# A change to a kernel

A Trainium2 kernel in raw Bass. Each change is traced through the code before it is run; then its result is given, and at the end why.

## The inputs

From the reference program:

~~~python
D_MODEL = 1024
BATCH = 1
SEQ = 512
DEPTH = 2
DEC_BATCH = 1
DEC_SEQ = 32
PAST_LEN = 256
CHUNK = 64
Q_BLOCK = 128
N_HEADS = 8
HEAD_DIM = 64
V_DIM = 2 * HEAD_DIM
ATTN_QK = N_HEADS * HEAD_DIM
ATTN_V = N_HEADS * V_DIM
D_LRU = D_MODEL
LRU_BLOCKS = 16
LRU_BW = D_LRU // LRU_BLOCKS
CONV_W = 4
LRU_C = 8.0
D_FF = 4 * D_MODEL
EPS = 1e-6
NEG = -1e30
IN_SIZES = (ATTN_QK, ATTN_QK, ATTN_QK, ATTN_QK, ATTN_V, D_LRU, D_LRU, D_MODEL, D_MODEL)
D_IN = 4 * ATTN_QK + ATTN_V + 2 * D_LRU + 2 * D_MODEL
kernel_name = "hybrid_diffattn_rglru_streaming_step"
_drawn_inputs = setup_inputs
def setup_inputs(seed: int = 0) -> dict:
    key = jax.random.key(seed)
    ks = jax.random.split(key, 32)
    f32 = jnp.float32
    nrm = lambda k, s, sc: jax.random.normal(k, s, f32) * sc
    gain = lambda k, s: 1.0 + 0.05 * jax.random.normal(k, s, f32)
    u = jax.random.uniform(ks[20], (DEPTH, D_LRU), f32, 0.9, 0.999)
    a_base = u ** (1.0 / LRU_C)
    lru_lambda = jnp.log(a_base) - jnp.log1p(-a_base)
    return {
        'x_prompt': nrm(ks[0], (BATCH, SEQ, D_MODEL), 1.0),
        'x_sample': nrm(ks[1], (DEC_BATCH, DEC_SEQ, D_MODEL), 1.0),
        'cache_k': nrm(ks[2], (DEPTH, DEC_BATCH, PAST_LEN, 2 * N_HEADS, HEAD_DIM), 1.0),
        'cache_v': nrm(ks[3], (DEPTH, DEC_BATCH, PAST_LEN, N_HEADS, V_DIM), 1.0),
        'state_conv': nrm(ks[4], (DEPTH, DEC_BATCH, CONV_W - 1, D_LRU), 1.0),
        'state_lru': nrm(ks[5], (DEPTH, DEC_BATCH, D_LRU), 0.5),
        'w_in': nrm(ks[6], (DEPTH, D_MODEL, D_IN), D_MODEL ** -0.5),
        'lambda_q1': nrm(ks[7], (DEPTH, HEAD_DIM), 0.1),
        'lambda_k1': nrm(ks[8], (DEPTH, HEAD_DIM), 0.1),
        'lambda_q2': nrm(ks[9], (DEPTH, HEAD_DIM), 0.1),
        'lambda_k2': nrm(ks[10], (DEPTH, HEAD_DIM), 0.1),
        'g_sub': gain(ks[11], (DEPTH, V_DIM)),
        'conv_w': nrm(ks[12], (DEPTH, CONV_W, D_LRU), CONV_W ** -0.5),
        'conv_b': nrm(ks[13], (DEPTH, D_LRU), 0.01),
        'w_rg': nrm(ks[14], (DEPTH, LRU_BLOCKS, LRU_BW, LRU_BW), LRU_BW ** -0.5),
        'b_rg': nrm(ks[15], (DEPTH, D_LRU), 0.01),
        'w_ig': nrm(ks[16], (DEPTH, LRU_BLOCKS, LRU_BW, LRU_BW), LRU_BW ** -0.5),
        'b_ig': nrm(ks[17], (DEPTH, D_LRU), 0.01),
        'lru_lambda': lru_lambda,
        'w_branch_attn': nrm(ks[18], (DEPTH, ATTN_V, D_MODEL), ATTN_V ** -0.5),
        'w_branch_lru': nrm(ks[19], (DEPTH, D_LRU, D_MODEL), D_LRU ** -0.5),
        'w_out': nrm(ks[21], (DEPTH, D_MODEL, D_MODEL), D_MODEL ** -0.5),
        'w_up': nrm(ks[22], (DEPTH, D_MODEL, D_FF), D_MODEL ** -0.5),
        'w_down': nrm(ks[23], (DEPTH, D_FF, D_MODEL), D_FF ** -0.5),
        'g_mix_pre': gain(ks[24], (DEPTH, D_MODEL)),
        'g_mix_post': gain(ks[25], (DEPTH, D_MODEL)),
        'g_mlp_pre': gain(ks[26], (DEPTH, D_MODEL)),
        'g_mlp_post': gain(ks[27], (DEPTH, D_MODEL)),
    }
def setup_inputs(seed=0):
    import zlib
    import numpy as np
    out = dict(_drawn_inputs(seed))
    spreads = {}
    factors = {'lambda_q2': 3.328, 'b_rg': 29.665, 'b_ig': 8.0}
    for name, (base, spread) in spreads.items():
        noise = np.random.default_rng([zlib.crc32(name.encode()), seed]).standard_normal(out[name].shape)
        drawn = base * np.exp(spread * noise) if base else spread * noise
        out[name] = __import__('jax').numpy.asarray(drawn.astype(out[name].dtype))
    for name, factor in factors.items():
        out[name] = (out[name] * factor).astype(out[name].dtype)
    return out
~~~

## The kernel

This version passes the check below. Parts that the changes do not touch are left out, as marked.

~~~python
import math
from contextlib import ExitStack
import concourse.bass as bass
from concourse import mybir
P = 128
ALU = mybir.AluOpType
ACT = mybir.ActivationFunctionType
F32 = mybir.dt.float32
F32R = mybir.dt.float32r
EPS = 1e-6
NHEAD = 8
HD = 64
# ... lines 13 to 15 left out
KT = 8
NS = 32
NP_ = 512
NT = NS + NP_
HT = NT // 2
# ... lines 21 to 31 left out
HW = (288, 256)
HC = (slice(0, 288), slice(288, 544))
# ... lines 34 to 40 left out
def need(eng, sem, value, first=False):
    if first or isinstance(value, int) and value <= 0:
        return
    eng.wait_ge(sem, value)
class TileNo:
    def __init__(self, value, slot, hi=None, held=None, deep=False, apart=0):
        self.value, self.slot, self.deep, self.apart = value, slot, deep, apart
        self.hi = (slot if deep else slot % 2) if hi is None else hi
        self.held = (0 if deep else value - 1) if held is None else held
# ... lines 50 to 55 left out
def hybrid_encoder(nc, A, out):
    DEPTH = A["w_in"].shape[0]
    with ExitStack() as ctx:
        base = (nc.sbuf_base + 31) // 32 * 32
        arena = {}
        def at(name, shape, dt, offset):
            size = 4
            for s in shape[1:]:
                size *= s
            assert offset + size <= nc.sbuf_usable_end, (name, offset + size)
            arena[name] = (offset, size)
            return nc.alloc_sbuf_tensor_at(name, shape, dt, offset=offset)
# ... lines 68 to 78 left out
        def sem(name):
            return ctx.enter_context(nc.semaphore(name))
        TILE = NT * 4
        X = sb("X", [P, KT, NT])
# ... lines 83 to 85 left out
        W_HI_AT = room(2 * KT * P * 4)
        S_AT = room(14592)
        w_hi = at("w_hi", [P, 5, KT, P], F32R, W_HI_AT)
# ... lines 89 to 94 left out
        gs = sb("gs", [P, 2])
        neg_lam = sb("neg_lam", [P, 2])
        eps_col = sb("eps_col", [P, 1])
        warm = sb("warm", [P, 1])
        rs_tok = sb("rs_tok", [P, 5])
        mx = sb("mx", [P, 2, 4])
        neg_mx = sb("neg_mx", [P, 2, 4])
        lsum = sb("lsum", [P, 2, 4])
        rl = sb("rl", [P, 2, 4])
        rl2 = sb("rl2", [P, 2, 2])
        rs = sb("rs", [P, NT])
        last = sb("last", [P, 2, 8, KT])
# ... lines 107 to 114 stand in the diff
        O = at("O", [P, KT, NT], F32, BIG)
        o_lo = at("o_lo", [P, KT, NT], F32R, BIG)
        h_sample = at("h_sample", [P, KT, 2, NS], F32R, BIG + 7 * TILE)
        L = at("L", [P, KT, NT], F32, BIG + KT * TILE)
        l_lo = at("l_lo", [P, KT, NT], F32R, BIG + KT * TILE)
        GA = at("GA", [P, KT, NT], F32, BIG + 2 * KT * TILE)
        m_lo = at("m_lo", [P, KT, NT], F32R, BIG + 2 * KT * TILE)
# ... lines 122 to 129 stand in the diff
        pk_hi = at("pk_hi", [P, 2, PAST], F32R, V_AT + 10240)
        pk_lo = at("pk_lo", [P, 2, PAST], F32R, V_AT + 12288)
        pv_hi = at("pv_hi", [P, 2, 2 * VD], F32R, V_AT + 14336)
        pv_lo = at("pv_lo", [P, 2, 2 * VD], F32R, V_AT + 16384)
        o_hi = at("o_hi", [P, KT, NT], F32R, V_AT)
        Y = at("Y", [P, KT, NT], F32, V_AT)
        s1 = at("s1", [P, 1792], F32, S_AT)
        s2 = at("s2", [P, 1024], F32, S_AT + 7168)
        pt_lo = at("pt_lo", [P, 1024], F32R, S_AT + 10496)
        stage = at("stage", [P, 2, 5, P], F32, S_AT + 4096)
        sq_o = at("sq_o", [P, NT], F32, S_AT + 9216)
        rr_end = at("rr_end", [P, NT], F32, S_AT + 9216 + TILE)
        R_AT = room(7 * 552 * 4)
# ... lines 143 to 150 left out
        acc_x = at("acc_x", [P, NT], F32, R_AT)
        acc_y = at("acc_y", [P, NT], F32, R_AT + 4576)
        sq = at("sq", [P, 2, NT], F32, R_AT + 4576 + TILE)
        rn = at("rn", [P, NT], F32, R_AT + 4576 + 3 * TILE)
        r2q = at("r2q", [P, NT], F32, R_AT + 4576 + 4 * TILE)
        x_in = at("x_in", [P, 5, KT * P], F32, BIG)
        rows = at("rows", [32, KT * P], F32, BIG + 5 * 4096)
        lq = at("lq", [P, 2, 4, HD], F32, BIG + 6 * 4096)
        lprod = at("lprod", [P, HD], F32, BIG + 7 * 4096)
        lsc = at("lsc", [P, 8, KT * 2], F32, BIG + 7 * 4096 + 256)
        gain_row = at("gain_row", [KT, P], F32, BIG + 7 * 4096 + 1024)
        y_out = at("y_out", [P, 5, 2, 512], F32, BIG)
        last_t = at("last_t", [P, P], F32, BIG + 5 * 4096)
        PJ = ctx.enter_context(nc.psum_tensor("PJ", [P, 2, 2, 512], F32))
        PX = ctx.enter_context(nc.psum_tensor("PX", [P, 4, 512], F32))
        w_landed = [sem(f"w_landed{i}") for i in range(WR + 1)]
        w_hi_ready, w_lo_ready, tile_done, evacuated = map(sem, ("w_hi_ready", "w_lo_ready", "tile_done", "evacuated"))
        x_landed = [sem(f"x_landed{g}") for g in range(5)]
        par_landed, lam_landed, gain_landed, gain_turned, gain_ready = map(sem, ("par_landed", "lam_landed", "gain_landed", "gain_turned", "gain_ready"))
        small_landed, x_in_act, x_in_dve = map(sem, ("small_landed", "x_in_act", "x_in_dve"))
        const_step, ident_ready = sem("const_step"), sem("ident_ready")
        lambda_chain, param_chain = sem("lambda_chain"), sem("param_chain")
        x_turned, par_turned, par_step, lam_step, lam_act = map(
            sem, ("x_turned", "par_turned", "par_step", "lam_step", "lam_act"))
        h_sample_ready = sem("h_sample_ready")
        h_hi_ready, h_lo_ready, x_squared, x_summed, x_ssq, x_rs = map(
            sem, ("h_hi_ready", "h_lo_ready", "x_squared", "x_summed", "x_ssq", "x_rs"))
        y_squared, y_summed, y_ssq, y_rs, y_scaled, x_new = map(
            sem, ("y_squared", "y_summed", "y_ssq", "y_rs", "y_scaled", "x_new"))
        half_done, half_evacuated, first_halves_out, xsq_ready, xsq_added = map(
            sem, ("half_done", "half_evacuated", "first_halves_out", "xsq_ready", "xsq_added"))
        rs_turned, rs_tok_ready = sem("rs_turned"), sem("rs_tok_ready")
        rs_tok_own, v_sample_low = sem("rs_tok_own"), sem("v_sample_low")
        qk_hi_ready, qk_lo_ready, k_turned, k_staged = map(sem, ("qk_hi_ready", "qk_lo_ready", "k_turned", "k_staged"))
        v_bank_done, v_hi_ready, v_lo_ready = sem("v_bank_done"), sem("v_hi_ready"), sem("v_lo_ready")
        stored = [sem("stored0"), sem("stored1")]
        v_stored = sem("v_stored")
        past_landed, past_turned, pk_hi_ready, pk_lo_ready, pv_hi_ready, pv_lo_ready = map(
            sem, ("past_landed", "past_turned", "pk_hi_ready", "pk_lo_ready", "pv_hi_ready", "pv_lo_ready"))
        bias_ready, scores_done, biased, max_ready, exp_done, norm_step, p_ready = map(
            sem, ("bias_ready", "scores_done", "biased", "max_ready", "exp_done", "norm_step", "p_ready"))
        p_turned, pt_hi_ready, pt_lo_ready, pv_done, o_placed = map(
            sem, ("p_turned", "pt_hi_ready", "pt_lo_ready", "pv_done", "o_placed"))
        o_squared, o_ssq, o_rs, o_normed, o_hi_ready, o_lo_ready = map(
            sem, ("o_squared", "o_ssq", "o_rs", "o_normed", "o_hi_ready", "o_lo_ready"))
        wg_zero, wg_landed, hist_ready, conv_first, conv_step, gates_done, lru_act, lru_step = map(
            sem, ("wg_zero", "wg_landed", "hist_ready", "conv_first", "conv_step", "gates_done", "lru_act", "lru_step"))
        gelu_done, ga_done, gb_done, l_hi_ready, l_lo_ready, b_scaled, m_hi_ready, m_lo_ready = map(
# ... lines 199 to 204 stand in the diff
        def own_wait(eng):
            eng.nop(nofuse=True)
        def out_bank(grp, half):
            if grp in (1, 2):
                return PX[:, 2, :] if (grp, half) == (1, 0) else PJ[:, 1, 0, :] if (grp, half) == (1, 1) else PX[:, 3 * half, :]
            if grp == 3:
                return PX[:, 1, :] if half == 0 else PJ[:, 1, 1, :]
            return PJ[:, 0, half, :]
        def raw(n):
            return first_raw[:] if n.slot == WR else w_raw[:, n.slot, :, :]
        def low(n):
            return first_lo if n.slot == WR else w_lo[:, n.slot, :, :]
        def mixer_tile(l, first, r, j):
            return TileNo(TL * l + first + 4 * r + j, j, deep=True, apart=2 * l + 1)
        def pair_tile(l, p, i):
# ... lines 220 to 224 left out
            hi = 2 if i == 5 else (i + p + (i > 5)) % 2
            return TileNo(n, i % WR, hi, n - (2 if i in (5, 6, 7) else 1), apart=2 * l + 1)
# ... lines 227 to 232 left out
        def mlp_tile(l, c, later, j):
            n = TL * l + (T_MLP + 32 * c) + later + j
            if isinstance(n, int) and n == TL * l + T_MLP:
                return TileNo(n, WR, WR, 0, deep=True, apart=2 * l + 1)
            return TileNo(n, j, deep=True, apart=2 * l + 2)
        def trio_bank(j, h):
            return PJ[:, j, h, 0:HW[h]] if j < 2 else PX[:, 2 + h, 0:HW[h]]
# ... lines 240 to 247 left out
        def halves(t):
            return t.rearrange("p (a b) -> p a b", a=2)
        def cols(g):
            return slice(0, P) if g == 0 else slice(NS + P * (g - 1), NS + P * g)
# ... lines 252 to 264 left out
        def turned_block(t, i, kt):
            qs = Q_ORDER[UNITS[t][0]]
            w, n = (NS, 3) if qs == 0 else (P, qs)
            return slice(w * (n * i + kt), w * (n * i + kt) + w)
        def wide_pt(p, u, lo):
            if u == 1:
                flat = (pt_lo if lo else pt_hi)[:]
            else:
                flat = (l_lo if lo else m_lo)[:, 2 * p:2 * p + 2, :].rearrange("p a b -> p (a b)")[:, 0:1024]
            return flat.rearrange("p (k c) -> p k c", k=4)
        def narrow_pt(lo):
            return (pt_lo if lo else pt_hi)[:, 0:768].rearrange("p (u c) -> p u c", u=2)
        def sample_pt(lo):
            return (pt_lo if lo else pt_hi)[:, 768:768 + 6 * NS]
        def pt_part(p, t, lo):
            qi, heads = UNITS[t]
            qs = Q_ORDER[qi]
            if qs == 0:
                return sample_pt(lo)
            if qs < 3:
                return narrow_pt(lo)[:, :, 0:P] if qs == 1 else narrow_pt(lo)[:, :, P:3 * P]
# ... lines 286 to 297 left out
        def proj(n):
            return PJ[:, n.slot % 2, :, 0:HT]
# ... lines 300 to 320 left out
        def _(sp):
# ... lines 322 to 326 left out
            def load(n, source):
                sp.wait_ge(tile_done, n.value - WR + 1)
# ... lines 329 to 381 left out
        def _(pool):
# ... lines 383 to 401 left out
            def load_gate_weights(l, p):
# ... lines 403 to 405 left out
                own_wait(pool)
# ... lines 407 to 411 left out
            def load_past(l, p):
# ... lines 413 to 421 left out
                own_wait(pool)
# ... lines 423 to 430 left out
            def add_squares(l, h):
                def add(k, by):
                    pool.tensor_tensor(Y[:, k:k + 2, HC[h]], Y[:, k:k + 2, HC[h]], Y[:, by:by + 2, HC[h]], ALU.add).then_inc(xsq_added, 1)
# ... lines 434 to 440 left out
            def sample_copies(l):
                pool.wait_ge(tile_done, TL * l + 1)
                pool.tensor_copy(h_sample[:, :, 0, :], h_hi[:, :, 0:NS])
                pool.tensor_copy(h_sample[:, :, 1, :], h_lo[:, :, 0:NS]).then_inc(h_sample_ready, 1)
            def store_k(l, p, m):
# ... lines 446 to 448 left out
                own_wait(pool)
# ... lines 450 to 452 left out
            def store_v(l, p):
                n = TL * l + 12 * p
                pool.wait_ge(evacuated, n + 5)
                own_wait(pool)
                pool.dma_start(out["prompt_v"][l, 0].rearrange("(g t) h d -> t g (h d)", t=P)[:, :, 256 * p:256 * p + 256],
                               v_rows_at(p)).then_inc(v_stored, 16)
                pool.wait_ge(evacuated, n + 6)
                own_wait(pool)
                pool.dma_start(out["sample_v"][l, 0].rearrange("t h d -> t (h d)")[:, 256 * p:256 * p + 256], v_sample_at(p)).then_inc(v_stored, 16)
            for l in range(DEPTH):
                for p in range(4):
# ... lines 464 to 470 left out
                    for i in range(4):
                        pool.wait_ge(qk_hi_ready, 4 * g + i + 1)
                        pool.tensor_tensor(qk_lo[:, i, :], T[:, i % 2, :], qk_hi[:, i, :].bitcast(F32), ALU.subtract).then_inc(qk_lo_ready, 1)
# ... lines 474 to 483 left out
                with pool.Fori(0, KT) as i:
                    pool.wait_ge(m_hi_ready, KT * l + i + 1)
                    own_wait(pool)
                    pool.tensor_tensor(m_lo[:, i, :], GB[:, i, :], m_hi[:, i, :].bitcast(F32), ALU.subtract).then_inc(m_lo_ready, 1)
                for c in range(2):
                    with pool.Fori(0, 4) as r:
                        for j in range(4):
                            i = 4 * r + j
                            pool.wait_ge(u_hi_ready, 32 * l + 16 * c + i + 1)
                            own_wait(pool)
                            pool.tensor_tensor(u_lo[:, i, :], T[:, j % 2, :], u_hi[:, i, :].bitcast(F32), ALU.subtract).then_inc(u_lo_ready, 1)
# ... lines 495 to 505 left out
        def _(pe):
# ... lines 507 to 511 left out
            def tile_in(n):
                pe.wait_ge(w_lo_ready, n.value + 1)
            def gemm(n, src, k0, buf, free, first=True, end=True, ks=range(KT), waits=None):
                if ks[0] == 0:
                    tile_in(n)
                    need(pe, evacuated, free)
                for k in ks:
                    if waits is not None:
                        pe.wait_ge(waits[0], waits[1] + k)
                    w = (w_hi[:, n.hi, k, :], low(n)[:, k, :])
                    for a, b in ((0, 0), (0, 1), (1, 0)):
                        for half in range(2):
                            mm = pe.matmul(PJ[:, buf, half, 0:HT], w[a], src[b][:, k0 + k, HT * half:HT * half + HT],
# ... lines 525 to 530 stand in the diff
                    w = (w_hi[:, n.hi, k, :], low(n)[:, k, :])
                    for a, b in ((0, 0), (0, 1), (1, 0)):
                        mm = pe.matmul(o, w[a], src[b][:, k0 + k, HC[h]], start=first and k == 0 and a + b == 0, stop=end and k == KT - 1 and a == 1)
                return mm
            def half_sum(bank, src, start=True, stop=True):
                return pe.matmul(PX[:, bank, 0:src.shape[-1]], ones[:], src, start=start, stop=stop)
            def x_sums(l, h, ks, added, start=True, stop=True):
                pe.wait_ge(xsq_added, 5 * l + 3 * h + added)
                for k in ks:
                    mm = half_sum(h, Y[:, k, HC[h]], start and k == ks[0], stop and k == ks[-1])
                if stop:
                    mm.then_inc(x_ssq, 1)
            def y_half_sum(l, s, h):
                pe.wait_ge(y_summed, sums(l, s) + ((7, 9) if s == 0 else (7, 8))[h])
                half_sum(h, acc_y[:, HC[h]]).then_inc(y_ssq, 1)
# ... lines 546 to 562 left out
            def trio(S, tiles):
                l = S // 2
                n, n1, n2 = tiles
                for h in range(2):
                    for k in range(KT):
                        if h == 0 and k == 0:
                            tile_in(n)
                            if S > 0:
                                pe.wait_ge(evacuated, n.value - 1)
                        pe.wait_ge(h_lo_ready, 16 * S + 8 * h + k + 1)
                        mm = half_gemm(n, H, 0, trio_bank(0, h), h, (k,))
                        if h == 1 and k == KT - 1:
                            mm.then_inc(tile_done, 1)
                        if k == 0 and S > 0:
                            if h == 0:
                                tile_in(n1)
                                pe.wait_ge(half_evacuated, 3 * ((S - 1) // 2) + (2 if S % 2 else 3))
                            else:
                                pe.wait_ge(evacuated, n.value)
                        elif k == 0 and h == 0:
                            tile_in(n1)
                        mm = half_gemm(n1, H, 0, trio_bank(1, h), h, (k,))
                        if k == KT - 1:
                            mm.then_inc(tile_done if h == 1 else half_trio, 1)
                        if h == 0 and k == 4:
                            tile_in(n2)
# ... lines 589 to 592 left out
                        if h == 1 or k >= 4:
                            mm = half_gemm(n2, H, 0, trio_bank(2, h), h, later)
                        if h == 1 and k == KT - 1:
                            mm.then_inc(tile_done, 1)
# ... lines 597 to 608 left out
            def fourth(S, n):
# ... lines 610 to 614 left out
                pe.wait_ge(evacuated, n.value - 1)
                half_gemm(n, H, 0, trio_bank(1, 1), 1, range(KT)).then_inc(tile_done, 1)
# ... lines 617 to 634 left out
            def turn_k(l, p, m):
                g = 4 * l + p
                n = TileNo(TL * l, 0) + 12 * p + 2 + m
                pe.wait_ge(evacuated, n.value + 1)
# ... lines 639 to 653 left out
            def v_groups(l, p, grps):
# ... lines 655 to 658 left out
                for grp in grps:
                    if grp == 1:
                        tile_in(n1)
                        pe.wait_ge(evacuated, n.value - (3 if p == 0 else 1))
                    if grp == 0:
                        if p == 0:
                            pe.wait_ge(h_sample_ready, l + 1)
                        pe.wait_ge(evacuated, n.value)
                    at_ = PJ[:, 1, 0, 0:256] if grp == 0 else PJ[:, 0, (grp - 1) // 2, 256 * ((grp - 1) % 2):][:, 0:256]
                    o = at_.rearrange("p (u c) -> p u c", u=2)
                    for k in range(KT):
                        w = (his[:, :, k, :], los[:, :, k, :])
                        if grp == 0:
                            both = h_sample[:, k, :, :].rearrange("p a t -> p (a t)")
# ... lines 673 to 682 left out
                    if grp == 0:
                        mm.then_inc(tile_done, 2)
            def scores(l, p, s):
# ... lines 686 to 691 left out
                need(pe, biased, 2 * sg, first=p + s == 0)
                QK = (qk_hi, qk_lo)
                PK = (pk_hi, pk_lo)
                R = (slice(0, HD), slice(HD, 2 * HD))
# ... lines 696 to 708 left out
            def turn_p(l, p, t):
# ... lines 710 to 713 left out
                need(pe, pt_lo_ready, NU * g + t, first=p + t == 0)
                if t == 0 and p > 0:
                    pe.wait_ge(o_rs, 4 * g - 1)
                if qs == 0:
                    own_wait(pe)
                for i, u in enumerate(heads):
                    src = s1_at(qi, u)
                    for kt in range(3 if qs == 0 else qs):
                        o = turned_block(t, i, kt)
                        if qs > 0:
                            mm = pe.transpose(PX[:, 2, o], src[:, P * kt:P * kt + P], ident[:])
                        elif kt < 2:
                            mm = pe.transpose(PX[:, 2, o], src[:, P * kt:P * kt + P], ident[0:NS, 0:NS])
                        else:
                            mm = pe.transpose(PX[0:NS, 2, o], src[:, PAST:NKS], ident[0:NS, 0:NS])
                mm.then_inc(p_turned, 1)
            def weigh_v(l, p, v):
# ... lines 731 to 735 left out
                need(pe, o_placed, NW * g + v, first=p + v == 0)
                V, PV = (v_hi, v_lo), (pv_hi, pv_lo)
                passes = ((0, 0), (0, 1), (1, 0))
                if v < 2:
                    for kt in range(4):
                        c = slice(0, 2 * P) if kt < 3 else slice(P, 2 * P)
# ... lines 742 to 748 left out
                                               narrow_pt(b)[:, u, (0, 2 * P)[kt]:(2 * P, 3 * P)[kt]], start=kt + a + b == 0, stop=kt == 1 and a == 1)
                else:
                    for u in range(2):
                        for kt in range(3):
                            o = turned_block(6, u, kt)
                            for a, b in passes:
                                if kt < 2:
                                    w, pt = PV[a][:, kt, VD * u:VD * u + VD], sample_pt(b)[:, o]
                                else:
                                    w, pt = V[a][0:NS, 0, u, :], sample_pt(b)[0:NS, o]
                                mm = pe.matmul(PX[:, 3, NS * u:NS * u + NS], w, pt, start=kt + a + b == 0, stop=kt == 2 and a == 1)
                mm.then_inc(pv_done, 1)
# ... lines 761 to 780 stand in the diff
                half_gemm(n, U_, 0, trio_bank(1, 0), 0, range(KT), end=False)
                tile_in(n1)
                half_gemm(n1, U_, 8, trio_bank(1, 0), 0, range(KT), first=False).then_inc(half_done, 1)
                half_gemm(n, U_, 0, trio_bank(1, 1), 1, range(0, 6), end=False)
                y_half_sum(l, 1, 0)
                half_gemm(n, U_, 0, trio_bank(1, 1), 1, range(6, 8), end=False).then_inc(tile_done, 1)
                half_gemm(n1, U_, 8, trio_bank(1, 1), 1, range(KT), first=False).then_inc(tile_done, 1)
            pe.wait_ge(ident_ready, 1)
            pe.wait_ge(x_landed[0], 16)
            for k in range(KT):
                mm = pe.transpose(PX[:, 0, NS * k:NS * k + NS], x_in[0:NS, 0, P * k:P * k + P], ident[0:NS, 0:NS])
            mm.then_inc(x_turned, 1)
            turn_x(1)
# ... lines 794 to 796 left out
            for l in range(DEPTH):
                for p in range(4):
# ... lines 799 to 807 left out
                    else:
                        gemm(n, H, 0, 0, n.value - 1)
                        weigh_v(l, p - 1, NW - 1)
                        turn_past(l, p)
                        gemm(n1, H, 0, 1, n.value)
                        pe.wait_ge(pk_lo_ready, g + 1)
                        gates(l, p - 1, 0)
                        gemm(n2, H, 0, 0, n.value + 1)
                        sub_ssq(l, p - 1, 0)
                        gemm(n3, H, 0, 1, n.value + 2, ks=range(0, 4))
                        turn_k(l, p, 0)
                        gemm(n3, H, 0, 1, n.value + 2, ks=range(4, 8))
# ... lines 820 to 835 left out
                    for j in range(12):
                        i = pair_tile(l, p, 6 + j // 2)
                        gemm(i, H, 0, i.slot % 2, i.value - 1, ks=range(4 * (j % 2), 4 * (j % 2) + 4))
# ... lines 839 to 845 left out
                for i in range(8):
                    n = gate_b_tile(l, i)
                    gemm(n, H, 0, n.slot % 2, n.value - 1)
# ... lines 849 to 860 left out
                for first, src, ready in ((T_WA, (o_hi, o_lo), o_lo_ready), (T_WL, (l_hi, l_lo), l_lo_ready)):
                    with pe.Fori(0, KT // 4) as r:
                        for j in range(4):
                            n = mixer_tile(l, first, r, j)
                            gemm(n, src, 0, j % 2, n.value - 1, waits=(ready, 8 * l + 1) if j == 0 else None)
                M = (m_hi, m_lo)
                for i in range(6):
                    n = out_tile(l, i)
                    gemm(n, M, 0, i % 2, n.value - 1, waits=(m_lo_ready, 8 * l + 1) if i == 0 else None)
                n, n1 = out_tile(l, 6), out_tile(l, 7)
                tile_in(n)
                pe.wait_ge(evacuated, n.value - 1)
                half_gemm(n, M, 0, trio_bank(0, 0), 0, range(KT)).then_inc(half_done, 1)
                tile_in(n1)
                pe.wait_ge(evacuated, n.value)
# ... lines 876 to 878 left out
                half_gemm(n, M, 0, trio_bank(0, 1), 1, range(4, 8)).then_inc(tile_done, 1)
                half_gemm(n1, M, 0, trio_bank(1, 1), 1, range(KT)).then_inc(tile_done, 1)
# ... lines 881 to 910 left out
        def _(act):
            def split_hi(n, first=False):
                act.wait_ge(w_landed[n.slot], n.landed())
                need(act, tile_done, n.held, first=first)
                act.activation(w_hi[:, n.hi, :, :], raw(n), ACT.Copy).then_inc(w_hi_ready, 1)
            def load_table(func):
                act.activation(warm[:], eps_col[:], func)
            def h_chunk(S, h, c):
# ... lines 919 to 924 left out
                for k in CHUNKS[c]:
                    act.activation(h_hi[:, k, HC[h]], X[:, k, HC[h]], ACT.Copy, scale=pre_gain(S, k)).then_inc(h_hi_ready, 1)
            def x_chunk_square(h, c):
                kk = slice(CHUNKS[c][0], CHUNKS[c][-1] + 1)
                act.activation(Y[:, kk, HC[h]], X[:, kk, HC[h]], ACT.Square).then_inc(xsq_ready, 1)
            def half_log(dst, ssq, value, done, h):
                act.wait_ge(ssq, value)
                act.activation(dst[:, HC[h]], PX[:, h, 0:HW[h]], ACT.Ln, scale=1.0 / (KT * P), bias=eps_col[:, 0:1]).then_inc(done, 1)
            def half_exp(dst, done, count, h):
                act.wait_ge(done, count)
                act.activation(dst[:, HC[h]], dst[:, HC[h]], ACT.Exp, scale=-0.5).then_inc(done, 1)
# ... lines 936 to 950 left out
            def mix_out(l, i, h=None):
# ... lines 952 to 954 left out
                else:
                    act.wait_ge(tile_done, n.value + 1)
# ... lines 957 to 961 left out
                if h is None:
                    act.activation(halves(to), proj(n), ACT.Square, scale=0.5).then_inc(y_squared, 1)
                    act.activation(halves(Y[:, i, :]), proj(n), ACT.Copy, scale=gain(l, i, R_GPOST)).then_inc(evacuated, 1)
                else:
                    o = trio_bank(n.slot % 2, h)
                    act.activation(to[:, HC[h]], o, ACT.Square, scale=0.5).then_inc(y_squared, 1)
                    act.activation(Y[:, i, HC[h]], o, ACT.Copy, scale=gain(l, i, R_GPOST)).then_inc(half_evacuated if h == 0 else evacuated, 1)
            def f_square(l, m, h=None):
# ... lines 970 to 977 left out
                act.activation(to[:, c], Y[:, m, c], ACT.Square).then_inc(y_squared, 1)
                act.activation(Y[:, m, c], Y[:, m, c], ACT.Copy, scale=gain(l, m, R_MPOST)).then_inc(f_gained, 1)
# ... lines 980 to 1008 left out
            def qk_split(l, p, i):
                g = 4 * l + p
                act.wait_ge(evacuated, TL * l + 12 * p + i + 1)
                act.activation(qk_hi[:, i, :], T[:, i % 2, :], ACT.Copy).then_inc(qk_hi_ready, 1)
# ... lines 1013 to 1020 left out
            def v_split(l, p):
                n = TL * l + 12 * p
                act.wait_ge(evacuated, n + 5)
                act.activation(v_hi[:, 1:5, :, :].rearrange("p g u c -> p g (u c)"), v_rows_at(p), ACT.Copy).then_inc(v_hi_ready, 1)
                act.wait_ge(evacuated, n + 6)
# ... lines 1026 to 1031 left out
            def exponents(l, p, s):
# ... lines 1033 to 1035 left out
                for u in range(2):
                    buf = s1_at(qi, u) if m == 0 else s2_at(qi, u)
# ... lines 1038 to 1063 left out
            def gelu(l, p, u):
                act.wait_ge(evacuated, TL * l + 12 * p + 8 + u + 1)
                act.wait_ge(v_stored, 32 * (4 * l + p + 1))
                act.activation(L[:, 2 * p + u, :], T[:, u, :], ACT.Gelu_apprx_tanh).then_inc(gelu_done, 1)
            def gate_a(l, p, u):
                act.wait_ge(evacuated, TL * l + 12 * p + 10 + u + 1)
                act.activation(GA[:, 2 * p + u, :], T[:, u, :], ACT.Tanh, scale=0.5).then_inc(ga_done, 1)
            def conv_start(l, p, u):
                g2 = 2 * (4 * l + p) + u
                f = 2 * p + u
                act.wait_ge(evacuated, TL * l + 12 * p + 6 + u + 1)
# ... lines 1075 to 1098 left out
            def sub_log(l, p, u):
# ... lines 1100 to 1102 left out
                act.activation(halves(rr(p)), PX[:, 2:4, 0:HT], ACT.Ln, scale=1.0 / VD, bias=eps_col[:, 0:1]).then_inc(o_rs, 1)
# ... lines 1104 to 1107 left out
            def up_four(l, c, r):
                first = isinstance(r, int) and c == 0
                for j in range(4):
# ... lines 1111 to 1115 left out
                    act.wait_ge(evacuated, n.value + 1)
                    act.activation(T[:, j % 2, :], T[:, j % 2, :], ACT.Square).then_inc(relu2_done, 1)
                    act.wait_ge(relu2_done, 16 * (2 * l + c) + i + 1)
                    if not isinstance(r, int):
                        own_wait(act)
                    act.activation(u_hi[:, i, :], T[:, j % 2, :], ACT.Copy).then_inc(u_hi_ready, 1)
# ... lines 1122 to 1180 left out
            for l in range(DEPTH):
# ... lines 1182 to 1241 left out
                for i in range(8):
# ... lines 1243 to 1255 left out
                    act.wait_ge(evacuated, n.value + 1)
                    act.activation(GB[:, i, :], T[:, i % 2, :], ACT.Tanh, scale=0.5).then_inc(gb_done, 1)
# ... lines 1258 to 1270 left out
                with act.Fori(0, KT // 4) as r:
                    for j in range(4):
                        n, i = mixer_tile(l, T_WA, r, j), 4 * r + j
                        split_hi(n + 2)
                        if j == 0:
                            act.wait_ge(tile_done, TL * l + T_WA)
                        act.wait_ge(lru_step, 12 * (8 * l + i + 1))
                        own_wait(act)
                        act.activation(l_hi[:, i, :], L[:, i, :], ACT.Copy).then_inc(l_hi_ready, 1)
                with act.Fori(0, KT // 4) as r:
                    for j in range(4):
# ... lines 1282 to 1284 left out
                        own_wait(act)
# ... lines 1286 to 1298 left out
                for c in range(2):
# ... lines 1300 to 1302 left out
                    if c == 0:
                        down_four(l, c, 0)
                        act.wait_ge(x_ssq, 3 * l + 3)
                        act.activation(halves(r2q[:]), PX[:, 0:2, 0:HT], ACT.Ln, scale=1.0 / (KT * P), bias=eps_col[:, 0:1]).then_inc(x_rs, 1)
# ... lines 1307 to 1328 left out
        def _(dve):
            def split_lo(n):
                dve.wait_ge(w_hi_ready, n.value + 1)
                dve.tensor_tensor(low(n)[:], raw(n), w_hi[:, n.hi, :, :].bitcast(F32), ALU.subtract).then_inc(w_lo_ready, 1)
            def h_rest(S, h, c):
                for k in CHUNKS[c]:
                    dve.wait_ge(h_hi_ready, 16 * S + 8 * h + k + 1)
                    dve.scalar_tensor_tensor(out=h_lo[:, k, HC[h]], in0=X[:, k, HC[h]], scalar=pre_gain(S, k),
                                             in1=h_hi[:, k, HC[h]].bitcast(F32), op0=ALU.mult, op1=ALU.subtract).then_inc(h_lo_ready, 1)
            def x_sum(l, k):
                if k > 0:
# ... lines 1340 to 1342 left out
                    dve.tensor_tensor(acc_x[:], acc_x[:], sq[:, k % 2, :], ALU.add).then_inc(x_summed, 1)
            def y_sum(l, s, t, c=slice(0, NT)):
# ... lines 1345 to 1347 left out
                dve.tensor_tensor(acc_y[:, c], acc_y[:, c], sq[:, t % 2, c], ALU.add).then_inc(y_summed, 1)
            def x_chunk(l, s, h, c):
# ... lines 1350 to 1359 left out
                dve.tensor_tensor(X[:, kk, HC[h]], X[:, kk, HC[h]], Y[:, kk, HC[h]], ALU.add).then_inc(x_new, 1)
# ... lines 1361 to 1390 left out
            def first_two_out(S):
# ... lines 1392 to 1406 left out
                for j in range(2):
                    dve.wait_ge(tile_done, n.value + j + 1)
                    if S % 2:
                        dve.tensor_scalar(T[:, j, HC[1]], trio_bank(j, 1), 0.0, None, ALU.max).then_inc(evacuated, 1)
                    else:
                        dve.tensor_tensor(T[:, j, HC[1]], trio_bank(j, 1), rs[:, HC[1]], ALU.mult).then_inc(evacuated, 1)
            def f_last(l, h):
# ... lines 1414 to 1416 left out
                else:
                    dve.wait_ge(tile_done, n.value + 1)
# ... lines 1419 to 1422 left out
                else:
                    i.then_inc(evacuated, 2)
                    dve.wait_ge(evacuated, n.value + 1)
                dve.tensor_tensor(Y[:, 7, HC[h]], Y[:, 7, HC[h]], r2q[:, HC[h]], ALU.mult).then_inc(f_scaled, 1)
            def times_rs(dst, n):
                dve.wait_ge(tile_done, n.value + 1)
                dve.tensor_tensor(halves(dst), proj(n), halves(rs[:]), ALU.mult).then_inc(evacuated, 1)
            def qk_tile(l, p, i):
# ... lines 1431 to 1438 left out
                else:
                    dve.wait_ge(tile_done, n.value + 1)
                    dve.tensor_tensor(T[:, i % 2, HC[0]], trio_bank(2 if i == 2 else 1, 0), rs[:, HC[0]], ALU.mult)
                    dve.tensor_tensor(T[:, i % 2, HC[1]], trio_bank(2 if i == 2 else 1, 1), rs[:, HC[1]], ALU.mult).then_inc(evacuated, 1)
            def v_rows(l, p, bank):
# ... lines 1444 to 1449 left out
                else:
                    dve.wait_ge(tile_done, TL * l + 12 * p + 6)
                    dve.tensor_scalar(v_sample_at(p), PJ[NS:2 * NS, 1, 0, 0:256], rs_tok[NS:2 * NS, 0:1], None, ALU.mult).then_inc(v_sample_low, 1)
# ... lines 1453 to 1455 left out
                if bank > 0:
                    i.then_inc(evacuated, 1)
# ... lines 1458 to 1465 left out
            def u_tile(l, p, u):
# ... lines 1467 to 1472 left out
                dve.wait_ge(tile_done, n.value + 1)
                dve.tensor_tensor(U[:, u, 3:3 + NS], PJ[:, n.slot % 2, 0, 0:NS], rs[:, 0:NS], ALU.mult)
                dve.tensor_tensor(U[:, u, 38:38 + HT - NS], PJ[:, n.slot % 2, 0, NS:HT], rs[:, NS:HT], ALU.mult)
                dve.tensor_tensor(U[:, u, 38 + HT - NS:38 + NP_], PJ[:, n.slot % 2, 1, 0:HT], rs[:, HT:NT], ALU.mult).then_inc(evacuated, 1)
# ... lines 1477 to 1489 left out
            def bias_max(l, p, s):
# ... lines 1491 to 1503 left out
                need(dve, p_ready, 10 * g + 2 * qi - 2 * (1 - m), first=p == 0 and s < 3)
                dve.wait_ge(scores_done, sg + 1)
                own_wait(dve)
                for u in range(2):
                    dve.tensor_tensor_reduce(out=s1_at(qi, u) if m == 0 else s2_at(qi, u), in0=PX[0:nr, u, 0:w],
                                             in1=bias_s[:, u, :] if nr == NS else bias_p[:, u, NP_ - w:NP_],
                                             scale=1.0, scalar=-3.0e38, op0=ALU.add, op1=ALU.max,
# ... lines 1511 to 1513 left out
            def combine(l, p, qi):
# ... lines 1515 to 1523 left out
                for u in range(2):
                    dve.wait_ge(norm_step, n + 3 + u)
                    dve.scalar_tensor_tensor(out=s1_at(qi, u), in0=s2_at(qi, u), scalar=rl2[0:nr, b, u:u + 1], in1=s1_at(qi, u),
                                             op0=ALU.mult, op1=ALU.add).then_inc(p_ready, 1)
# ... lines 1528 to 1535 left out
            def conv(l, p, u):
                g2, f = 2 * (4 * l + p) + u, 2 * p + u
                dve.wait_ge(conv_first, g2 + 1)
                for j in range(1, CW):
                    if j > 1:
                        dve.wait_ge(conv_step, 3 * g2 + j - 1)
                    dve.scalar_tensor_tensor(out=uc[:], in0=U[:, u, j:j + LW], scalar=gain(l, f, R_CW + j), in1=uc[:],
                                             op0=ALU.mult, op1=ALU.add).then_inc(conv_step, 1)
            def lru_a(l, p, u):
                g2 = 2 * (4 * l + p) + u
                need(dve, lru_step, 12 * g2, first=p + u == 0)
# ... lines 1547 to 1550 left out
                dve.scalar_tensor_tensor(out=tm[:], in0=tm[:], scalar=1.0, in1=tr[:], op0=ALU.add, op1=ALU.mult).then_inc(lru_step, 1)
                dve.scalar_tensor_tensor(out=ti[:], in0=ti[:], scalar=1.0, in1=uc[:], op0=ALU.add, op1=ALU.mult).then_inc(lru_step, 1)
            def lru_b(l, p, u):
# ... lines 1554 to 1558 left out
                dve.tensor_tensor_scan(tm[:, 0:NS], aa[:, 0:NS], ti[:, 0:NS], gain(l, f, R_SL), ALU.mult, ALU.add).then_inc(lru_step, 1)
                dve.tensor_tensor_scan(tm[:, PR:PR + NP_], aa[:, PR:PR + NP_], ti[:, PR:PR + NP_], 0.0, ALU.mult, ALU.add).then_inc(lru_step, 1)
# ... lines 1561 to 1563 left out
                dve.tensor_tensor(L[:, f, NS:NT], L[:, f, NS:NT], tm[:, PR:PR + NP_], ALU.mult).then_inc(lru_step, 1)
# ... lines 1565 to 1571 left out
                dve.wait_ge(o_rs, 2 * g2 + 2)
                dve.scalar_tensor_tensor(out=O[:, f, :], in0=O[:, f, :], scalar=gs[:, l:l + 1], in1=rr(p), op0=ALU.mult, op1=ALU.mult).then_inc(o_normed, 1)
            def up_four(l, c, r):
                first = isinstance(r, int) and c == 0
                for j in range(4):
                    n = mlp_tile(l, c, 4 * r, j)
                    if not first:
                        split_lo(n + 2)
                    if not (first and j < 2):
                        dve.wait_ge(u_lo_ready, 16 * (2 * l + c) + 4 * r + j - 1)
                        dve.wait_ge(tile_done, n.value + 1)
                        if first:
# ... lines 1584 to 1590 stand in the diff
                        for k in ((), (1,), (2, 3, 4), (5, 6, 7))[j]:
                            x_sum(l, k)
# ... lines 1593 to 1601 stand in the diff
                dve.tensor_tensor(Y[:, m, :], Y[:, m, :], r2q[:], ALU.mult).then_inc(f_scaled, 1)
            def down_four(l, c, r):
                for j in range(2):
                    m, n = 2 * r + j, mlp_tile(l, c, 16 + 4 * r, 2 * j)
                    for half in range(2):
# ... lines 1607 to 1617 stand in the diff
                            y_sum(l, 1, m - 1)
            def down_end(l):
                for half in range(2, 4):
                    split_lo(mlp_tile(l, 1, 28, half))
                if l < DEPTH - 1:
                    split_lo(pair_tile(l + 1, 0, 0))
                f_tile(l, 6)
                y_sum(l, 1, 5)
                if l < DEPTH - 1:
                    split_lo(pair_tile(l + 1, 0, 1))
                y_sum(l, 1, 6)
                f_last(l, 0)
                y_sum(l, 1, 7, HC[0])
# ... lines 1631 to 1690 left out
            for l in range(DEPTH):
                for j in range(2):
                    i = dve.tensor_tensor_reduce(out=lprod[:], in0=lq[:, l, 2 * j, :], in1=lq[:, l, 2 * j + 1, :], scale=1.0, scalar=0.0,
                                                 op0=ALU.mult, op1=ALU.add, accum_out=lsc[:, 6, 2 * l + j:2 * l + j + 1])
# ... lines 1695 to 1720 left out
            for l in range(DEPTH):
# ... lines 1722 to 1806 left out
                with dve.Fori(0, KT // 4) as r:
                    for j in range(4):
# ... lines 1809 to 1812 left out
                        dve.wait_ge(tile_done, n.value + 1)
                        dve.wait_ge(ga_done, 8 * (l + 1))
                        dve.scalar_tensor_tensor(out=halves(GA[:, i, :]), in0=halves(GA[:, i, :]), scalar=1.0, in1=proj(n),
                                                 op0=ALU.add, op1=ALU.mult).then_inc(evacuated, 1)
                with dve.Fori(0, KT // 4) as r:
                    for j in range(4):
                        n, i = mixer_tile(l, T_WL, r, j), 4 * r + j
                        split_lo(n + 2)
                        dve.wait_ge(tile_done, n.value + 1)
                        dve.wait_ge(gb_done, 8 * (l + 1))
                        dve.scalar_tensor_tensor(out=halves(GB[:, i, :]), in0=halves(GB[:, i, :]), scalar=1.0, in1=proj(n),
                                                 op0=ALU.add, op1=ALU.mult).then_inc(evacuated, 1)
                        dve.wait_ge(evacuated, n.value + 1)
                        dve.tensor_tensor(GB[:, i, :], GB[:, i, :], GA[:, i, :], ALU.add).then_inc(b_scaled, 1)
# ... lines 1827 to 1887 left out
~~~

## The check

Each version is built for the chip and then run in the instruction-level simulator with its race detector on. The run must end, and the outputs must be finite and agree with the reference within bounds. A version can fail by a data race, a semaphore race, a deadlock, NaN or inf, wrong values, a read of memory that it has not written, or a refusal by the build. The simulator fills memory that was never written with NaN and refuses most reads of bytes that still belong to an earlier tile.

## Change 1, to the kernel above

~~~diff
--- before.py
+++ after.py
@@ -107,8 +107,8 @@
         w_gate = sb("w_gate", [P, 2, 2, P])
         T = sb("T", [P, 2, NT])
         H_AT = room(2 * KT * TILE)
-        h_hi = at("h_hi", [P, KT, NT], F32R, H_AT)
-        h_lo = at("h_lo", [P, KT, NT], F32R, H_AT + KT * TILE)
+        h_both = at("h_both", [P, 2, KT, NT], F32R, H_AT)
+        h_hi, h_lo = h_both[:, 0], h_both[:, 1]
         l_hi = at("l_hi", [P, KT, NT], F32R, H_AT)
         m_hi = at("m_hi", [P, KT, NT], F32R, H_AT + KT * TILE)
         BIG = room(4 * KT * TILE)
@@ -122,8 +122,8 @@
         qk_hi = at("qk_hi", [P, 4, NT], F32R, BIG + 3 * KT * TILE)
         qk_lo = at("qk_lo", [P, 4, NT], F32R, BIG + 3 * KT * TILE + 4 * TILE)
         GB = at("GB", [P, KT, NT], F32, BIG + 3 * KT * TILE)
-        u_hi = at("u_hi", [P, 16, NT], F32R, BIG)
-        u_lo = at("u_lo", [P, 16, NT], F32R, BIG + 16 * TILE)
+        u_both = at("u_both", [P, 2, 16, NT], F32R, BIG)
+        u_hi, u_lo = u_both[:, 0], u_both[:, 1]
         V_AT = room(5 * 256 * 4 * 2 + 8192)
         v_hi = at("v_hi", [P, 5, 2, VD], F32R, V_AT)
         v_lo = at("v_lo", [P, 5, 2, VD], F32R, V_AT + 5120)
@@ -199,6 +199,7 @@
             sem, ("gelu_done", "ga_done", "gb_done", "l_hi_ready", "l_lo_ready", "b_scaled", "m_hi_ready", "m_lo_ready"))
         relu2_done, u_hi_ready, u_lo_ready, f_scaled = map(sem, ("relu2_done", "u_hi_ready", "u_lo_ready", "f_scaled"))
         f_gained, half_trio = sem("f_gained"), sem("half_trio")
+        parts_added, f_begun, f_added = map(sem, ("parts_added", "f_begun", "f_added"))
         out_turned, last_turned, last_placed, out_stored = map(sem, ("out_turned", "last_turned", "last_placed", "out_stored"))
         out_placed, out_placed_dve = sem("out_placed"), sem("out_placed_dve")
         last_stored = sem("last_stored")
@@ -525,6 +526,26 @@
                                            start=first and k == 0 and a + b == 0, stop=end and k == KT - 1 and a == 1)
                 if ks[-1] == KT - 1:
                     mm.then_inc(tile_done, 1)
+            def parts_gemm(n, src, k0, buf, free, first=True, end=True, waits=None):
+                hi, lo, both = src
+                tile_in(n)
+                need(pe, evacuated, free)
+                o, both_o = PJ[:, buf, 0, 0:HW[0]], PJ[:, buf, 1, :].rearrange("p (a c) -> p a c", a=2)
+                for k in range(KT):
+                    if waits is not None:
+                        pe.wait_ge(waits[0], waits[1] + k)
+                    begin, last_k = first and k == 0, end and k == KT - 1
+                    wh, wl = w_hi[:, n.hi, k, :], low(n)[:, k, :]
+                    pe.matmul(o, wh, hi[:, k0 + k, HC[0]], start=begin, stop=False)
+                    if k > 0:
+                        pe.matmul(both_o[:, 1, :], wl, hi[:, k0 + k, HC[1]], start=False, stop=False, skip_group_check=True)
+                    pe.matmul(o, wh, lo[:, k0 + k, HC[0]], start=False, stop=False)
+                    pe.matmul(both_o, wh, both[:, :, k0 + k, HC[1]], start=begin, stop=last_k, skip_group_check=True)
+                    if k == 0:
+                        pe.matmul(both_o[:, 1, :], wl, hi[:, k0 + k, HC[1]], start=False, stop=False, skip_group_check=True)
+                    mm = pe.matmul(o, wl, hi[:, k0 + k, HC[0]], start=False, stop=last_k)
+                    if k == KT - 1:
+                        mm.then_inc(tile_done, 1)
             H = (h_hi, h_lo)
             def half_gemm(n, src, k0, o, h, ks, first=True, end=True):
                 for k in ks:
@@ -761,20 +782,20 @@
             def up_four(l, c, r):
                 for j in range(4):
                     n = mlp_tile(l, c, 4 * r, j)
-                    gemm(n, H, 0, j % 2, n.value - 2 if isinstance(r, int) and j == 0 else n.value - 1)
+                    parts_gemm(n, (h_hi, h_lo, h_both), 0, j % 2, n.value - 2 if isinstance(r, int) and j == 0 else n.value - 1)
             def down_four(l, c, r):
                 first = isinstance(r, int)
                 for j in range(4):
                     n = mlp_tile(l, c, 16 + 4 * r, j)
                     half, fresh = j % 2, first and j < 2
-                    gemm(n, (u_hi, u_lo), 8 * half, j // 2, (n.value - 1 if fresh else n.value - 2) if half == 0 else 0,
+                    parts_gemm(n, (u_hi, u_lo, u_both), 8 * half, j // 2, (n.value - 1 if fresh else n.value - 2) if half == 0 else 0,
                          first=half == 0, end=half == 1,
                          waits=(u_lo_ready, 16 * (2 * l + c) + 8 * half + 1) if fresh else None)
             def down_end(l):
                 U_ = (u_hi, u_lo)
                 for half in range(2):
                     n = mlp_tile(l, 1, 28, half)
-                    gemm(n, U_, 8 * half, 0, n.value - 2 if half == 0 else 0, first=half == 0, end=half == 1)
+                    parts_gemm(n, (u_hi, u_lo, u_both), 8 * half, 0, n.value - 2 if half == 0 else 0, first=half == 0, end=half == 1)
                 n, n1 = mlp_tile(l, 1, 28, 2), mlp_tile(l, 1, 28, 3)
                 tile_in(n)
                 pe.wait_ge(evacuated, n.value - 2)
@@ -1584,7 +1605,12 @@
                             dve.tensor_scalar(T[:, j % 2, HC[0]], trio_bank(2 if j == 2 else 1, 0), 0.0, None, ALU.max)
                             dve.tensor_scalar(T[:, j % 2, HC[1]], trio_bank(2 if j == 2 else 1, 1), 0.0, None, ALU.max).then_inc(evacuated, 1)
                         else:
-                            dve.tensor_scalar(halves(T[:, j % 2, :]), proj(n), 0.0, None, ALU.max).then_inc(evacuated, 1)
+                            dve.tensor_scalar(T[:, j % 2, HC[0]], PJ[:, j % 2, 0, 0:HW[0]], 0.0, None, ALU.max)
+                            dve.tensor_copy(T[:, j % 2, HC[1]], PJ[:, j % 2, 1, HW[1]:]).then_inc(parts_added, 1)
+                            dve.wait_ge(parts_added, 2 * (28 * l + 16 * c + 4 * r + j - 4) + 1)
+                            dve.tensor_tensor(T[:, j % 2, HC[1]], T[:, j % 2, HC[1]], PJ[:, j % 2, 1, 0:HW[1]], ALU.add).then_inc(parts_added, 1)
+                            dve.wait_ge(parts_added, 2 * (28 * l + 16 * c + 4 * r + j - 4) + 2)
+                            dve.tensor_scalar(T[:, j % 2, HC[1]], T[:, j % 2, HC[1]], 0.0, None, ALU.max).then_inc(evacuated, 1)
                     if first and j == 2:
                         split_lo(mlp_tile(l, 0, 4, 1))
                     if first:
@@ -1593,9 +1619,10 @@
             def f_tile(l, m):
                 n = mlp_tile(l, 1, 16 + 2 * m - 2 * (m % 2), 2 * (m % 2))
                 dve.wait_ge(tile_done, n.value + 2)
-                for half in range(2):
-                    cl = slice(HT * half, HT * half + HT)
-                    dve.tensor_tensor(Y[:, m, cl], Y[:, m, cl], PJ[:, m % 2, half, 0:HT], ALU.add).then_inc(evacuated, 1)
+                dve.tensor_tensor(Y[:, m, HC[1]], Y[:, m, HC[1]], PJ[:, m % 2, 1, 0:HW[1]], ALU.add).then_inc(f_added, 1)
+                dve.tensor_tensor(Y[:, m, HC[0]], Y[:, m, HC[0]], PJ[:, m % 2, 0, 0:HW[0]], ALU.add).then_inc(evacuated, 1)
+                dve.wait_ge(f_added, 7 * l + m + 1)
+                dve.tensor_tensor(Y[:, m, HC[1]], Y[:, m, HC[1]], PJ[:, m % 2, 1, HW[1]:], ALU.add).then_inc(evacuated, 1)
                 dve.wait_ge(evacuated, n.value + 2)
                 if m == 0:
                     dve.wait_ge(x_rs, 6 * l + 6)
@@ -1607,11 +1634,12 @@
                         split_lo(n + (half + 2))
                     if c == 0:
                         dve.wait_ge(tile_done, n.value + 2)
-                        for half in range(2):
-                            cl = slice(HT * half, HT * half + HT)
-                            if not isinstance(r, int) and half == 0:
-                                own_wait(dve)
-                            dve.tensor_copy(Y[:, m, cl], PJ[:, j, half, 0:HT]).then_inc(evacuated, 1)
+                        if not isinstance(r, int):
+                            own_wait(dve)
+                        dve.tensor_copy(Y[:, m, HC[1]], PJ[:, j, 1, 0:HW[1]]).then_inc(f_begun, 1)
+                        dve.tensor_copy(Y[:, m, HC[0]], PJ[:, j, 0, 0:HW[0]]).then_inc(evacuated, 1)
+                        dve.wait_ge(f_begun, 8 * l + 2 * r + j + 1)
+                        dve.tensor_tensor(Y[:, m, HC[1]], Y[:, m, HC[1]], PJ[:, j, 1, HW[1]:], ALU.add).then_inc(evacuated, 1)
                     else:
                         f_tile(l, m)
                         if m > 1:
~~~

### Trace

1. The diff, hunk by hunk.
 - `h_both` `[P,2,KT,NT]` at `H_AT` replaces `h_hi` and `h_lo`, which become views of it.
 - `u_both` `[P,2,16,NT]` at `BIG` does the same for `u_hi` and `u_lo`.
 - New semaphores are `parts_added`, `f_begun` and `f_added`.
 - New `parts_gemm` on PE writes `PJ[:,buf,0,0:288]` and all 512 columns of `PJ[:,buf,1]`.
 - PE `up_four`, `down_four` and the first pair of `down_end` call it.
 - DVE `up_four`, `f_tile` and the c == 0 arm of `down_four` read the new layout.

2. Views. `h_lo` stood at `H_AT + KT*TILE`. `h_both[:,1]` starts 8*544*4 = 8*TILE bytes in, the same place. `u_lo` stood at `BIG + 16*TILE`, and `u_both[:,1]` starts there too. The sizes, 16 and 32 TILE, fill the unchanged rooms `2*KT*TILE` and `4*KT*TILE`, so no space is added. Every byte that `both` reads is written through `h_hi`, `h_lo`, `u_hi` or `u_lo`, which are views of the same tensor. Printed uses index all three view axes, such as `u_hi[:, i, :]`, which a view accepts as a handle does. That a loop register may index a slice of a slice rests on the builder; no printed line denies it.

3. Operand shapes. `both[:, :, k0 + k, HC[1]]` is [128,2,256], with an element step of 4352 (h) or 8704 (u) between parts. That stays in the row and is a later dimension along the partition. It streams 512 columns, the limit. `both_o` is 2×256 fp32 = 2048 bytes, one bank. The `o` output is 288 columns in the other bank. Dimension 0 is partitions throughout, and F32R meets F32R. The operands are legal.

4. Accumulation flags. Does `start=begin` on one output wipe another's partial sum? The Trainium skill's PSUM page says a first matmul clears the written bits of its whole 2 KiB bank.
 - At k = 0 in the second bank, the wide matmul (`wh` with hi and lo) comes first with start and writes all 512 columns. Then `wl`×hi adds to columns 256..511 with `start=False`.
 - At k = 1 `wl`×hi adds first and the wide one follows without start.
 - At k = 7 of an ending tile the wide matmul is last in that bank with `stop=True`, covering both parts.
 - `o` starts only at its own first matmul and stops at its own last, in a separate bank.
 - With `first=False` no start occurs, so half 1 of a down pair adds to half 0, which had `end=False`.

 Nothing is wiped. `skip_group_check=True` covers the subregion adds; that it is an accepted keyword cannot be seen in the printed lines.

5. The arithmetic. Columns 0..255 hold wh·hi, and 256..511 hold wh·lo + wl·hi. The old three passes were (0,0), (0,1), (1,0), the same terms. Bank 0 holds all three for tokens 0..287. The consumers must add the parts for tokens 288..543, and steps 7 to 9 show they do.

6. PE releases. Each call increments `tile_done` once, on the last `o` matmul. PE matmuls complete in program order, so the second bank is final as well.
 - Up tile n uses buffer j%2 and waits `evacuated >= n-1`, which covers tile n-2 and those before it, the last user included.
 - The first up tile of c = 1 waits n-2, which covers down tiles n-4 and n-3 in buffer 0.
 - Down j = 0 waits n-1, covering the up tile in buffer 0. At j = 2 the wait n-2 covers the last up tile in buffer 1. Later pairs wait n-2, covering both halves of the pair at n-4.

 Could the first of two `evacuated` increments of a pair release its bank early? The value n-2 counts both tiles of that pair, so the last read is included. The waits on `u_lo_ready` still run over k as 16*(2l+c)+8*half+1+k, before both the hi and lo reads.

7. DVE `up_four`. Per tile it takes tokens 0..287 with max, copies 256..511 of the bank to `T[...,HC[1]]`, waits, adds 0..255, waits, and applies max in place. Each of these has at most one PSUM input. The count is 2*(28l+16c+4r+j-4)+1 and +2. The c = 0, r = 0 group never enters this arm, since `first` takes the trio arm or skips. So l = 0, c = 0, r = 1, j = 0 gives index 0, waits 1 and 2. At c = 1, r = 0, j = 0 the index is 12, after 12 tiles. At r = 3, j = 3 it is 27; layer 1 starts at 28. Exact, with 56 increments a layer.

 Is the unsignalled HC[0] max visible to ACT when `evacuated` rises? VectorE is strict FIFO by the skill, the increment is on a later VectorE instruction, and that instruction itself waits for results of instructions issued after the HC[0] max. T's slot is free before the writes by the `u_lo_ready` wait for tile i-2.

8. DVE `down_four`, c = 0. The correction bank's low part is copied to Y with `f_begun`, then HC[0] is copied with `evacuated`, then a wait for 8l+2r+j+1 precedes the add of `PJ[:, j, 1, HW[1]:]`. At r = 0, j = 0 the value is 1; at r = 3, j = 1 it is 8; layer 1 begins at 9. Exact. `evacuated` still rises by two per pair. The read-after-write on Y is guarded. `own_wait` now stands only before the first copy: does the dynamic add need one? The printed `dve.wait_ge(evacuated, n.value + 1)` followed by the add on `GB[:, i, :]` has the same form, a register wait and a register-addressed tensor_tensor, and needs none.

9. `f_tile`. It adds 0..255 to HC[1] (`f_added`), adds HC[0] (`evacuated`), waits 7l+m+1, and adds 256..511 (`evacuated`). It runs for m = 0..5 and 6; m = 7 goes to `f_last`. So seven a layer: m = 0 waits 1, m = 6 waits 7, layer 1 m = 0 waits 8. The following `evacuated >= n+2` covers both later adds before the `r2q` multiply, and the first add is covered by `f_added`. Y's old values from c = 0 precede by the evacuation chain through PE's `tile_done`.

10. Remaining readers. `down_end` keeps `half_gemm` on `trio_bank(1, h)` for m = 7, matching `f_last`; only m = 6 changes, and its reader is `f_tile`. The other `proj(n)` readers serve `gemm` tiles, which keep HT halves. PE and DVE meet on one PJ bank only across the waits in step 6, so no bank conflict appears. Each new semaphore is raised and awaited by DVE alone, and each awaited increment precedes its wait in program order, so no cycle arises.

11. Forecast. No fault is found. The riskiest access is the 512-column write of `both_o` with start next to the narrow add on its upper half. It closes on the order at k = 0, where the wide `start=begin` comes before the `wl` matmul, and on `need(pe, evacuated, free)`. What remains is builder acceptance of the keyword and of dynamic indexing on views. A pass is expected.

Verdict before the run: it passes the check (chance of passing: 86 in 100).

### Result

The version passed the check. It also gave the right result on a Trainium2 chip.

## Why change 1 passed

A near version read memory that it had not written, or went out of bounds:

~~~text
RuntimeError: Attempt to read data for sbuf tensor h_both_75 (id: 32) accessed memory that's potentially conflicting with
  - h_hi_73 (line 67, 
~~~

From that version to this one:

~~~diff
--- before.py
+++ after.py
@@ -108,7 +108,6 @@
         T = sb("T", [P, 2, NT])
         H_AT = room(2 * KT * TILE)
-        h_hi = at("h_hi", [P, KT, NT], F32R, H_AT)
-        h_lo = at("h_lo", [P, KT, NT], F32R, H_AT + KT * TILE)
         h_both = at("h_both", [P, 2, KT, NT], F32R, H_AT)
+        h_hi, h_lo = h_both[:, 0], h_both[:, 1]
         l_hi = at("l_hi", [P, KT, NT], F32R, H_AT)
         m_hi = at("m_hi", [P, KT, NT], F32R, H_AT + KT * TILE)
@@ -124,8 +123,7 @@
         qk_lo = at("qk_lo", [P, 4, NT], F32R, BIG + 3 * KT * TILE + 4 * TILE)
         GB = at("GB", [P, KT, NT], F32, BIG + 3 * KT * TILE)
-        u_hi = at("u_hi", [P, 16, NT], F32R, BIG)
-        u_lo = at("u_lo", [P, 16, NT], F32R, BIG + 16 * TILE)
+        u_both = at("u_both", [P, 2, 16, NT], F32R, BIG)
+        u_hi, u_lo = u_both[:, 0], u_both[:, 1]
         V_AT = room(5 * 256 * 4 * 2 + 8192)
-        u_both = at("u_both", [P, 2, 16, NT], F32R, BIG)
         v_hi = at("v_hi", [P, 5, 2, VD], F32R, V_AT)
         v_lo = at("v_lo", [P, 5, 2, VD], F32R, V_AT + 5120)
@@ -540,9 +538,13 @@
                     wh, wl = w_hi[:, n.hi, k, :], low(n)[:, k, :]
                     pe.matmul(o, wh, hi[:, k0 + k, HC[0]], start=begin, stop=False)
-                    pe.matmul(both_o, wh, both[:, :, k0 + k, HC[1]], start=begin, stop=False)
+                    if k > 0:
+                        pe.matmul(both_o[:, 1, :], wl, hi[:, k0 + k, HC[1]], start=False, stop=False, skip_group_check=True)
                     pe.matmul(o, wh, lo[:, k0 + k, HC[0]], start=False, stop=False)
-                    pe.matmul(both_o[:, 1, :], wl, hi[:, k0 + k, HC[1]], start=False, stop=last_k, skip_group_check=True)
+                    pe.matmul(both_o, wh, both[:, :, k0 + k, HC[1]], start=begin, stop=last_k, skip_group_check=True)
+                    if k == 0:
+                        pe.matmul(both_o[:, 1, :], wl, hi[:, k0 + k, HC[1]], start=False, stop=False, skip_group_check=True)
                     mm = pe.matmul(o, wl, hi[:, k0 + k, HC[0]], start=False, stop=last_k)
-                mm.then_inc(tile_done, 1)
+                    if k == KT - 1:
+                        mm.then_inc(tile_done, 1)
             H = (h_hi, h_lo)
             def half_gemm(n, src, k0, o, h, ks, first=True, end=True):
~~~

The change could most easily have broken where one matmul reads both parts of an operand through a single access pattern, `both[:, :, k0 + k, HC[1]]`. What keeps it right is `h_hi, h_lo = h_both[:, 0], h_both[:, 1]`, and the same line for `u_both`: the ACT, DVE and Pool writes through `h_hi`, `h_lo`, `u_hi` and `u_lo` are writes to the tensor the matmul reads.

The near version allocated `h_hi` and `h_lo` separately and laid `h_both` over them at `H_AT`. The bytes were the intended ones, yet the run refused the read of `h_both_75` as "potentially conflicting with" `h_hi_73`. The deciding rule, from the check and its message, is that bytes are read through the tensor that last wrote them. In that version `u_both` was likewise a separate allocation at `BIG`, laid over `u_hi` and `u_lo`; the message as printed does not name it.

The near version also had another matmul order and stop placement. Its message does not speak of them, so this run does not show their effect.

The accumulation holds because, at k = 0, the wide `start=begin` write precedes the `wl` matmul into `both_o[:, 1, :]`, as the PSUM page's zero region requires.

The trace in hindsight. The forecast was right. Step 2 decided it: "views of the same tensor" names the property the near version lacked. Step 4 closes the accumulation risk correctly, and the counts hold: `parts_added` 2*28 = 56 a layer, `f_begun` 8, `f_added` 7. Step 6 rests partly on left-out lines for the trio tiles, and step 8 infers the loop rule from a similar line. The result settles its doubts in steps 2 and 4: loop-indexed views and `skip_group_check` are accepted.

To carry over. When one instruction starts reading two buffers through a joint access pattern, check that the writers' names are views of that same tensor, not separate allocations at the same bytes.
